# A change to a kernel

A Trainium2 kernel in Tile. Each change is traced through the code before it is run; then its result is given, and at the end why.

## The inputs

From the reference program:

~~~python
D_MODEL = 1024
BATCH = 1
SEQ = 512
DEPTH = 1
MEM_LEN = 256
CONV_W = D_MODEL
CONV_K = 3
SB_HEADS = 8
SB_HEAD_DIM = 128
SB_W = SB_HEADS * SB_HEAD_DIM
Q_BLOCK = 128
X_HEADS = 4
X_HEAD_DIM = D_MODEL // X_HEADS
D_FF = 2816
RMS_EPS = 1e-6
PROJ_SIZES = (CONV_W, CONV_W, CONV_W, SB_W, SB_W, SB_W, D_MODEL, D_MODEL)
kernel_name = 'hybrid_conv_stickbreak_macaron_layer'
_drawn_inputs = setup_inputs
def setup_inputs(seed: int = 0) -> dict:
    key = jax.random.key(seed)
    ks = jax.random.split(key, 21)
    f32 = jnp.float32
    def dense(k, shape):
        return jax.random.normal(k, shape, f32) * (shape[0] ** -0.5)
    def gain(k):
        return 1.0 + 0.01 * jax.random.normal(k, (D_MODEL,), f32)
    return {
        'x': jax.random.normal(ks[0], (BATCH, SEQ, D_MODEL), f32),
        'mem': jax.random.normal(ks[1], (BATCH, MEM_LEN, D_MODEL), f32),
        'g_ffn1': gain(ks[2]),
        'w_ffn1_gu': dense(ks[3], (D_MODEL, 2 * D_FF)),
        'w_ffn1_down': dense(ks[4], (D_FF, D_MODEL)),
        'g_mix': gain(ks[5]),
        'w_in': dense(ks[6], (D_MODEL, sum(PROJ_SIZES))),
        'b_gate': 0.01 * jax.random.normal(ks[7], (2 * D_MODEL,), f32),
        'conv_w': jax.random.normal(ks[8], (CONV_K, CONV_W), f32) * (CONV_K ** -0.5),
        'w_conv_out': dense(ks[9], (CONV_W, D_MODEL)),
        'w_attn_out': dense(ks[10], (SB_W, D_MODEL)),
        'w_o': dense(ks[11], (D_MODEL, D_MODEL)),
        'g_cross': gain(ks[12]),
        'g_mem': gain(ks[13]),
        'w_cq': dense(ks[14], (D_MODEL, D_MODEL)),
        'w_ckv': dense(ks[15], (D_MODEL, 2 * D_MODEL)),
        'w_co': dense(ks[16], (D_MODEL, D_MODEL)),
        'g_ffn2': gain(ks[17]),
        'w_ffn2_gu': dense(ks[18], (D_MODEL, 2 * D_FF)),
        'w_ffn2_down': dense(ks[19], (D_FF, D_MODEL)),
        'g_final': gain(ks[20]),
    }
def setup_inputs(seed=0):
    import zlib
    import numpy as np
    out = dict(_drawn_inputs(seed))
    spreads = {}
    factors = {'g_ffn1': 8.0,
     'g_mix': 6.147,
     'b_gate': 33.378,
     'g_cross': 64.0,
     'g_mem': 64.0,
     'g_ffn2': 64.0,
     'g_final': 34.837}
    for name, (base, spread) in spreads.items():
        noise = np.random.default_rng([zlib.crc32(name.encode()), seed]).standard_normal(out[name].shape)
        drawn = base * np.exp(spread * noise) if base else spread * noise
        out[name] = __import__('jax').numpy.asarray(drawn.astype(out[name].dtype))
    for name, factor in factors.items():
        out[name] = (out[name] * factor).astype(out[name].dtype)
    return out
~~~

## The kernel

This version passes the check below. Parts that the changes do not touch are left out, as marked.

~~~python
from contextlib import ExitStack, contextmanager
import concourse.bass as bass
import concourse.tile as tile
from concourse import mybir
from concourse._compat import with_exitstack
from concourse.masks import make_identity
F32 = mybir.dt.float32
F32R = mybir.dt.float32r
I32 = mybir.dt.int32
AF = mybir.ActivationFunctionType
ALU = mybir.AluOpType
AX = mybir.AxisListType
P = 128
S = 512
D = 1024
KC = D // P
M = 256
FF = 2816
FC = FF // P
HEADS = 8
XH = 4
EPS = 1e-6
G_FFN1, G_MIX, G_CROSS, G_MEM, G_FFN2 = (8 * i for i in range(5))
B_GC, B_GS = 40, 48
CW = 56
NCONST = 80
# ... lines 27 to 39 left out
WIDE = 1408
AHEAD = 2
UNITS_AHEAD, LOADS_AHEAD = 4, 5
@with_exitstack
def layer_kernel(ctx, tc, xt, xr, memt, consts, g_final, w_gu1, w_dn1, w_dt1, w_qk, w_v, w_cx, w_cb, w_gate,
                 w_mix, w_o, w_ck, w_cv, w_cq, w_co, w_gu2, w_dn2, w_dt2, out):
    nc = tc.nc
    cpool = ctx.enter_context(tc.tile_pool(name="cpool", bufs=1))
# ... lines 48 to 54 stand in the diff
            for name, n in bufs.items():
                pools[name] = s.enter_context(tc.tile_pool(name=nm(name), bufs=n, reuse_waits="tile"))
            yield
    names = {}
# ... lines 59 to 66 stand in the diff
        return psum.tile(list(shape), F32, tag="ps", name=nm("ps"))
    def zbank():
        return psum.tile([P, S], F32, tag="ps", name=nm("z"))
    cst = cpool.tile([P, NCONST], F32, name="cst")
    def col(base, i):
        return cst[:, base + i:base + i + 1]
    ident = cpool.tile([P, P], F32, name="ident")
    ones = cpool.tile([P, P], F32, name="ones")
    nc.gpsimd.memset(ones, 1.0)
# ... lines 76 to 78 left out
    for _ in range(8):
        nc.tensor.matmul(warm[:, :P], ones, ones, start=True, stop=True)
    make_identity(nc, ident)
    def mul(out_, a, b):
        nc.vector.tensor_tensor(out=out_, in0=a, in1=b, op=ALU.mult)
    def split_hi(hi, src, scale=None):
        if scale is None:
            nc.scalar.activation(hi, src, AF.Copy)
        else:
            nc.scalar.activation(hi, src, AF.Copy, scale=scale)
    def split_lo(lo, src, hi, scale=None):
        if scale is None:
            nc.vector.tensor_tensor(out=lo, in0=src, in1=hi.bitcast(F32), op=ALU.subtract)
# ... lines 92 to 100 stand in the diff
    def split_narrow(src, scale=None):
        t = act_tile(F32R)
        hi, lo = t[:, :M], t[:, M:]
        split_hi(hi, src, scale)
        split_lo(lo, src, hi, scale)
        return hi, lo
    def split_some(src, c):
        hi = act_tile(F32R)
        lo = act_tile(F32R)
# ... lines 110 to 112 left out
    def mm3(ps, wh, wl, xh, xl, first, last, **kw):
        nc.tensor.matmul(ps, wh, xh, start=first, stop=False, **kw)
        nc.tensor.matmul(ps, wh, xl, start=False, stop=False, **kw)
        nc.tensor.matmul(ps, wl, xh, start=False, stop=last, **kw)
    prog = []
    def step(fn, block=None, half=0, width=P):
        prog.append((fn, block, half, width))
    def run():
        order = [n for n, s in enumerate(prog) if s[1] is not None]
        blocks = []
        for n in order:
            if not any(b is prog[n][1] for b in blocks):
                blocks.append(prog[n][1])
# ... lines 126 to 146 stand in the diff
            while ready < min(want, len(order)):
                prepare(order[ready])
                ready += 1
            if block is None:
                fn()
            else:
                fn(*parts.pop(n))
                used += 1
        prog.clear()
    held = []
    def evacuate(fn):
        if held:
            held.append(fn)
        else:
            fn()
# ... lines 162 to 166 left out
        for fn in fns:
            fn()
    def tile_step(block, half, xs, evac, n=S, k0=0, ktot=KC, box=None):
        box = {} if box is None else box
        def fn(hi, lo):
            nk = hi.shape[1]
            if k0 == 0:
                box["ps"] = bank((P, n))
            ps = box["ps"]
            for k in range(nk):
                mm3(ps, hi[:, k, :], lo[:, k, :], *xs[k0 + k], k0 + k == 0, k0 + k == ktot - 1)
            if k0 + nk == ktot:
                evacuate(lambda: evac(ps))
        step(fn, block, half)
    def rows_steps(blocks, xs, ntok, evac):
        ps = {}
        for q in range(4):
            def fn(hi, lo, q=q):
                for t in range(ntok):
                    if q == 0:
                        ps[t] = bank()
                    c = slice(t * P, (t + 1) * P)
                    for k in range(2):
                        kk = 2 * q + k
                        xh, xl = xs[kk]
                        nc.tensor.matmul(ps[t], xh[:, c], hi[:, k, :], start=kk == 0, stop=False)
                        nc.tensor.matmul(ps[t], xh[:, c], lo[:, k, :], start=False, stop=False)
                        nc.tensor.matmul(ps[t], xl[:, c], hi[:, k, :], start=False, stop=kk == KC - 1)
                    if q == 3:
# ... lines 196 to 205 stand in the diff
            sq = self.square(h)
            if self.acc is None:
                self.acc = sq
            else:
                nc.vector.tensor_tensor(out=self.acc, in0=self.acc, in1=sq, op=ALU.add)
        def reduce(self, last=None):
            nt = self.n // P
            ps = zbank()
            parts = [self.acc] if last is None else [self.acc, last]
            for part in parts:
                for t in range(nt):
                    nc.tensor.matmul(ps[:, t:t + 1], part[:, t * P:(t + 1) * P], ones[:, 0:1],
                                     start=part is self.acc and t == 0, stop=part is parts[-1],
                                     skip_group_check=True)
            self.newton(ps[:, :nt])
        def newton(self, sums):
            nt = self.n // P
            v = spool.tile([P, nt], F32, tag="nv", name=nm("nv"))
            nc.vector.tensor_scalar(out=v, in0=sums, scalar1=1.0 / D, scalar2=EPS, op0=ALU.mult, op1=ALU.add)
            yi = spool.tile([P, nt], I32, tag="nyi", name=nm("nyi"))
            nc.vector.tensor_scalar(out=yi, in0=v.bitcast(I32), scalar1=1, scalar2=None,
                                    op0=ALU.logical_shift_right)
            y0 = spool.tile([P, nt], I32, tag="ny0", name=nm("ny0"))
            nc.vector.tensor_scalar(out=y0, in0=yi, scalar1=-1.0, scalar2=float(0x5F3759DF),
                                    op0=ALU.mult, op1=ALU.add)
            y = y0.bitcast(F32)
            for _ in range(3):
                a = spool.tile([P, nt], F32, tag="na", name=nm("na"))
                nc.vector.scalar_tensor_tensor(out=a, in0=y, scalar=-0.5, in1=y, op0=ALU.mult, op1=ALU.mult)
                b = spool.tile([P, nt], F32, tag="nb", name=nm("nb"))
                nc.vector.tensor_tensor(out=b, in0=a, in1=v, op=ALU.mult)
                y2 = spool.tile([P, nt], F32, tag="ny", name=nm("ny"), bufs=8)
                nc.vector.scalar_tensor_tensor(out=y2, in0=b, scalar=1.5, in1=y, op0=ALU.add, op1=ALU.mult)
                y = y2
            self.cols = y
        def diagonal(self):
            self.dg = act_tile(F32R), act_tile(F32R)
            for t in range(self.n // P):
                hi, lo = (d[:, t * P:(t + 1) * P] for d in self.dg)
# ... lines 245 to 261 left out
    class Unit:
        def __init__(self, fn, need=-1):
            self.fn, self.need, self.parts = fn, need, None
    class Plan:
        def __init__(self):
            self.steps, self.units, self.loads, self.loaded = [], [], [], 0
        def step(self, fn):
            self.steps.append((fn, None))
# ... lines 270 to 275 left out
        def start_loads(self, upto):
            while self.loaded < min(upto, len(self.loads)):
                self.loads[self.loaded]()
                self.loaded += 1
        def run(self):
            made = 0
            place = {id(u): n for n, u in enumerate(self.units)}
            for fn, last in self.steps:
                if last is not None:
                    while made < min(place[id(last)] + 1 + UNITS_AHEAD, len(self.units)):
                        x = self.units[made]
                        self.start_loads(x.need + 1 + LOADS_AHEAD)
                        x.parts = x.fn()
                        made += 1
# ... lines 290 to 302 stand in the diff
        EARLY = {1: ("x1", 1), 2: ("x2", None), 5: ("x1", "x3", "x1"), 3: ("x3", 1), 6: ("x1", "x1", "x2"),
                 7: ("x3", None), 4: ("x2", None)}
        LATE = {**EARLY, 2: ("x2", "x2", "x1"), 6: ("x1", None), 4: ("x1", None)}
        DMA_ONLY = {**EARLY, 5: ("x1", 2), 6: ("x1", 3), 4: ("x1", None)}
        def unit(self, i, u):
            tiles = [x for x in self.chain[i] if isinstance(x, str)]
            return self.plan.unit(lambda: self.make(i, u), max(self.at[x, u] for x in tiles))
# ... lines 310 to 317 stand in the diff
            if len(then) == 2:
                src, dst = (self.t[k, u] for k in then)
                nc.vector.tensor_tensor(out=dst, in0=dst, in1=src, op=ALU.add)
            elif then[0] is not None:
                nc.gpsimd.dma_start(out=x, in_=self.src[u][then[0]], accum_op=ALU.add)
            return [(hi[:, j:j + self.n], lo[:, j:j + self.n]) for j in range(0, m, self.n)]
    def mm_strassen(ps, sides, units, first, last, **kw):
        parts = [x for u in units for x in u.parts]
        for k, ((ah, al), (bh, bl)) in enumerate(zip(sides, parts)):
# ... lines 327 to 372 stand in the diff
            def evac(i, t, ps):
                t2 = t + 2
                plus, minus = ([c[:, x:x + 1] for x in range(4)] for c in (r.cols, negr))
                if i == 1:
                    copy(("g", t), ps, plus[t])
# ... lines 378 to 384 left out
                elif i == 6:
                    fused(a["u", t], ps, minus[t])
                    mul(a["g", t], a["g", t], a.pop(("u", t)))
                elif i == 7:
                    fused(a["u", t2], ps, minus[t2])
                elif i == 4:
                    copy(("g", t2), ps, plus[t2], AF.Silu)
# ... lines 392 to 398 stand in the diff
                    nc.tensor.transpose(out=ps[:, n * P:(n + 1) * P], in_=a["g", t][:, chunk * P:(chunk + 1) * P],
                                        identity=ident)
                nc.scalar.activation(e[:, 2 * c:2 * c + 2, :].rearrange("p k c -> p (k c)"), ps, AF.Copy)
            nc.vector.tensor_tensor(out=e[:, 4:7:2, :], in0=e[:, 1:4:2, :],
                                    in1=e[:, 0:1, :].to_broadcast([P, 2, 256]), op=ALU.subtract)
            nc.vector.tensor_tensor(out=e[:, 5, :], in0=e[:, 6, :], in1=e[:, 1, :], op=ALU.add)
            nc.vector.tensor_tensor(out=e[:, 7, :], in0=e[:, 5, :], in1=e[:, 2, :], op=ALU.subtract)
            nc.gpsimd.dma_start(out=spilled[:, :, place, :], in_=e[:, 1:, :])
        place, late, row = 0, None, 0
        for b, (_, n) in enumerate(BLOCKS):
# ... lines 409 to 415 stand in the diff
                    w.load(x, u)
# ... lines 417 to 424 stand in the diff
                if opens:
                    banks[name] = bank((P, n))
                ps = banks[name]
                sides = [tuple(x[:, k * 256 + t * P:k * 256 + (t + 1) * P] for x in parts[i]) for k in range(4)]
                mm_strassen(ps, sides, us, opens, True, skip_group_check=not opens)
                evac(i, t, ps)
            for p, i in enumerate(UP):
                if p in turns:
                    plan.step(turns[p])
                if b == 0:
                    plan.unit(lambda i=i: make_side(i), -1)
                us = [w.unit(i, u) for u in range(units)]
                for t in range(2):
                    plan.steps.append((lambda i=i, us=us, t=t, banks=banks, n=n, evac=evac:
                                       product(i, us, t, banks, n, evac), us[-1]))
            m = n // P // 2
            late = [lambda a=a, j=j, m=m, p=place + j: turn(a, j, m, p) for j in range(m)]
            place += m
        for job in late:
# ... lines 444 to 456 stand in the diff
                box["raw"] = side_tile(F32)[:, :m * 256]
                nc.sync.dma_start(out=box["raw"], in_=spilled[:, SIDE.index(i), a:a + m, :].rearrange("p n c -> p (n c)"))
            def make():
                sign = -1.0 if i == 6 else None
                hi, lo = (side_tile(F32R)[:, :m * 256] for _ in range(2))
                split_hi(hi, box["raw"], sign)
                split_lo(lo, box["raw"], hi, sign)
                return hi, lo
            return plan.unit(make, plan.load(load))
        def evac(i, t, ps):
# ... lines 467 to 474 stand in the diff
            if opens and a == 0:
                banks[name] = bank()
            ps = banks[name]
            sides = [tuple(x[:, k * 256 + t * P:k * 256 + (t + 1) * P] for x in sd.parts) for k in range(m)]
            mm_strassen(ps, sides, us, opens and a == 0, a + m == n, skip_group_check=not opens)
            if a + m == n:
                evac(i, t, ps)
        cuts = list(range(0, n, 4))
# ... lines 483 to 489 stand in the diff
            us = []
            for u in range(a // 2, (a + m + 1) // 2):
                for x, first in (("x1", 1), ("x3", 5), ("x2", 2)):
                    if i == first:
                        w.load(x, u)
# ... lines 495 to 548 stand in the diff
    negones = pools["c"].tile([P, P], F32R, name="negones")
    negtri = pools["c"].tile([P, P], F32R, name="negtri")
    nc.vector.tensor_scalar(out=ones_r, in0=ones, scalar1=1.0, scalar2=None, op0=ALU.mult)
    def late_constants():
# ... lines 553 to 565 left out
    def ev_q(hd, ps):
# ... lines 567 to 570 left out
    def ev_k(hd, ps):
# ... lines 572 to 574 left out
    qk_blocks = [w_qk[hd] for hd in range(HEADS)]
    def q_step(hd):
        tile_step(qk_blocks[hd], 0, xm, lambda ps: ev_q(hd, ps))
    def k_step(hd):
        tile_step(qk_blocks[hd], 1, xm, lambda ps: ev_k(hd, ps))
# ... lines 580 to 602 left out
        nc.scalar.activation(t, t, AF.Exp, scale=-1.0)
# ... lines 604 to 610 left out
        hi, lo = wide_tile(F32R), wide_tile(F32R)
# ... lines 612 to 623 left out
        t, sp, after = sps.pop(hd)
# ... lines 625 to 677 left out
    def ev_gate(m, j, ps, sig=True):
        t = act_tile()
        mul(t, ps, rm.row)
# ... lines 681 to 683 left out
    def sigmoid(m, j):
        nc.scalar.activation(gates[m, j], gates[m, j], AF.Sigmoid, bias=col((B_GC, B_GS)[j], m))
    gate_blocks = [w_gate[m] for m in range(KC)]
    def gate_step(m, j, sig=True):
# ... lines 688 to 695 stand in the diff
    values(0)
    cb_blocks = [w_cb[i] for i in range(KC // 2)]
    for hd in range(HEADS):
        late = hd < LATE
        step(lambda hd=hd: scores(hd))
        if hd < HEADS - 1:
            q_step(hd + 1)
            k_step(hd + 1)
# ... lines 704 to 707 left out
        tile_step(cx, 0, xm, ev_cc)
        step(lambda hd=hd: sticks(hd))
        tile_step(cx, 1, xm, lambda ps, hd=hd: ev_cx(hd, ps))
        tile_step(cb_blocks[hd // 2], hd % 2, xm, lambda ps, late=late: ev_cb(late, ps))
        step(lambda hd=hd, late=late: gather(hd, late))
        if hd == 3:
            values(1)
    step(lambda: (sigmoid(0, 0), sigmoid(0, 1)))
    def split_late(i):
        for lst in (ys, yc):
            lst[i] = split(lst[i])
    for m in range(1, KC):
        gate_step(m, 0)
        gate_step(m, 1)
        if m - 1 < LATE:
            step(lambda i=m - 1: split_late(i))
    mg = []
    def ev_conv_out(m, ps):
        mul(gates[m, 0], gates[m, 0], ps)
    def ev_attn_out(m, ps):
        g, f = gates.pop((m, 1)), gates.pop((m, 0))
        mul(g, g, ps)
        nc.vector.tensor_tensor(out=f, in0=f, in1=g, op=ALU.add)
        mg.append(split(f))
    for m in range(KC):
        block = w_mix[m]
        tile_step(block, 0, yc, lambda ps, m=m: ev_conv_out(m, ps))
        tile_step(block, 1, ys, lambda ps, m=m: ev_attn_out(m, ps))
# ... lines 736 to 753 stand in the diff
            tile_step(block, j, mg, lambda ps, m=2 * i + j: after_mixer(m, ps))
            if i == 0 and j == 0:
                step(load_mem)
            if i == 1 and j == 0:
                step(split_mem)
            if i == 3 and j == 0:
                step(rmem.reduce)
    step(hold)
# ... lines 762 to 772 left out
    for u in range(XH):
        block = w_ck[u]
# ... lines 775 to 787 left out
    def softmax(hd):
        for two in range(2):
# ... lines 790 to 807 left out
            for i in range(2):
                half = e[:, i * M:(i + 1) * M]
                nc.vector.tensor_scalar(out=half, in0=half, scalar1=rec[:, i:i + 1], scalar2=None, op0=ALU.mult)
                es[hd, 2 * two + i] = half
    def turn(hd):
        pt = [bank(), bank()]
        for t in range(4):
            for mc in range(2):
                nc.tensor.transpose(out=pt[mc][:, t * P:(t + 1) * P], in_=es[hd, t][:, mc * P:(mc + 1) * P],
                                    identity=ident)
# ... lines 818 to 838 left out
    step(lambda: mix(0))
    step(lambda: turn(1))
    step(lambda: softmax(2))
    cq_steps(3)
    step(lambda: mix(1))
    step(lambda: turn(2))
    step(lambda: softmax(3))
    cross_values(1)
# ... lines 847 to 853 stand in the diff
    for i in range(KC // 2):
        block = w_co[i]
# ... lines 856 to 904 stand in the diff
    return np.ascontiguousarray(
        w.reshape(k // P, P, n // 256, 2, P).transpose(2, 1, 3, 0, 4).reshape(n // 256, P, -1))
def _paired(a, b):
    import numpy as np
    k, n = a.shape
    both = np.stack([w.reshape(k // P, P, n // P, P).transpose(2, 1, 0, 3) for w in (a, b)], axis=2)
    return np.ascontiguousarray(both.reshape(n // P, P, -1))
# ... lines 912 to 914 left out
    for ks, (n, m) in ((k1, n1), (k1, n2), (k2, n2), (k2, n1)):
# ... lines 916 to 931 left out
def kernel(**inputs):
# ... lines 933 to 936 left out
    cb, cc, cx, q, k, v, gc, gs = (i["w_in"][:, D * n:D * (n + 1)] for n in range(8))
    def chan(a):
        return a.reshape(-1, P).T
    consts = np.concatenate(
        [chan(i[n]) for n in ("g_ffn1", "g_mix", "g_cross", "g_mem", "g_ffn2", "b_gate")]
        + [chan(i["conv_w"])], axis=1)
    dn1, dt1 = _down(i["w_ffn1_down"])
# ... lines 944 to 950 stand in the diff
        "w_gu1": _up(i["w_ffn1_gu"]),
        "w_dn1": dn1,
        "w_dt1": dt1,
        "w_qk": _paired(q, k),
# ... lines 955 to 970 left out
    for name, a in arrays.items():
        a = np.ascontiguousarray(a)
        feed[f"in_{name}"] = a
        args.append(nc.dram_tensor(f"in_{name}", a.shape, mybir.dt.from_np(a.dtype), kind="ExternalInput").ap())
    args.append(nc.dram_tensor("out_t", (S // P, P, D), F32, kind="ExternalOutput").ap())
# ... lines 976 to 979 left out
~~~

## The check

Each version is built for the chip and then run in the instruction-level simulator with its race detector on. The run must end, and the outputs must be finite and agree with the reference within bounds. A version can fail by a data race, a semaphore race, a deadlock, NaN or inf, wrong values, a read of memory that it has not written, or a refusal by the build. The simulator fills memory that was never written with NaN and refuses most reads of bytes that still belong to an earlier tile. Tile gives a tile its slot at its first write; tiles of one tag take their slots in the order in which the code first writes them, while other ready work may be reordered; a deadlock over slots is found when the kernel is built.

## Change 1, to the kernel above

~~~diff
--- before.py
+++ after.py
@@ -48,7 +48,13 @@
     spool = ctx.enter_context(tc.tile_pool(name="spool", bufs=4))
     psum = ctx.enter_context(tc.tile_pool(name="psum", bufs=8, space=bass.MemoryType.PSUM))
     dram = ctx.enter_context(tc.tile_pool(name="dram", bufs=1, space=bass.MemoryType.DRAM))
+    kept = ctx.enter_context(tc.tile_pool(name="kept", bufs=1))
+    KEPT = dict(x1=((P, 1024), 4), whi=((P, 1024), 3), wlo=((P, 1024), 3), E=((P, 4, S), 2), A=((P, S), 8),
+                first=((P, 1024), 2))
     pools = {}
+    def kept_tile(tag, dt=F32):
+        shape, n = KEPT[tag]
+        return kept.tile(list(shape), dt, tag=tag, name=nm(tag), bufs=n)
     @contextmanager
     def phase(**bufs):
         with ExitStack() as s:
@@ -59,8 +65,14 @@
     def nm(base):
         names[base] = names.get(base, 0) + 1
         return f"{base}{names[base]}"
-    def act_tile(dt=F32, shape=(P, S)):
-        return pools["a"].tile(list(shape), dt, tag="A", name=nm("a"))
+    def act_tile(dt=F32):
+        return pools["a"].tile([P, S], dt, tag="a", name=nm("a"))
+    def front():
+        out = [(kept_tile("A", F32R), kept_tile("A", F32R)) for _ in range(4)]
+        for _ in range(2):
+            t = kept_tile("E", F32R)
+            out += [(t[:, 0, :], t[:, 1, :]), (t[:, 2, :], t[:, 3, :])]
+        return out
     def wide_tile(dt=F32):
         return pools["a"].tile([P, WIDE], dt, tag="Z", name=nm("w"), bufs=3)
     def bank(shape=(P, S)):
@@ -92,9 +104,8 @@
         else:
             nc.vector.scalar_tensor_tensor(out=lo, in0=src, scalar=scale, in1=hi.bitcast(F32),
                                            op0=ALU.mult, op1=ALU.subtract)
-    def split(src, scale=None):
-        hi = act_tile(F32R)
-        lo = act_tile(F32R)
+    def split(src, scale=None, room=None):
+        hi, lo = room or (act_tile(F32R), act_tile(F32R))
         split_hi(hi, src, scale)
         split_lo(lo, src, hi, scale)
         return hi, lo
@@ -126,21 +137,21 @@
         raws, parts = [], {}
         def load():
             block = blocks[len(raws)]
-            raw = pools["w"].tile([P, 2048], F32, tag="raw", name=nm("raw"), bufs=2)
-            nc.sync.dma_start(out=raw[:, :block.shape[-1]], in_=block)
-            raws.append(raw)
+            raws.append([])
+            for half in range(2):
+                raw = kept_tile("x1")
+                nc.sync.dma_start(out=raw, in_=block[:, half * 1024:(half + 1) * 1024])
+                raws[-1].append(raw)
         def prepare(n):
             _, block, half, width = prog[n]
             at = next(i for i, b in enumerate(blocks) if b is block)
             while len(raws) < min(at + 2, len(blocks)):
                 load()
-            m = block.shape[-1] // 2
-            hi = pools["w"].tile([P, 1024], F32R, tag="whi", name=nm("whi"))
-            lo = pools["w"].tile([P, 1024], F32R, tag="wlo", name=nm("wlo"))
-            src = raws[at][:, half * m:(half + 1) * m]
-            split_hi(hi[:, :m], src)
-            split_lo(lo[:, :m], src, hi[:, :m])
-            parts[n] = tuple(t[:, :m].rearrange("p (k c) -> p k c", c=width) for t in (hi, lo))
+            hi, lo = kept_tile("whi", F32R), kept_tile("wlo", F32R)
+            src = raws[at][half]
+            split_hi(hi, src)
+            split_lo(lo, src, hi)
+            parts[n] = tuple(t.rearrange("p (k c) -> p k c", c=width) for t in (hi, lo))
         ready = used = 0
         for n, (fn, block, _, _) in enumerate(prog):
             want = 0 if n == 0 else used + 1 if block is None else used + 1 + AHEAD
@@ -196,10 +207,10 @@
                         evacuate(lambda t=t: evac(t, ps[t]))
             step(fn, blocks[q // 2], q % 2, 512)
     class Norm:
-        def __init__(self, n=S):
-            self.n, self.acc = n, None
+        def __init__(self, n=S, room=act_tile):
+            self.n, self.acc, self.room = n, None, room
         def square(self, h):
-            sq = act_tile()[:, :self.n]
+            sq = self.room()[:, :self.n]
             nc.scalar.activation(sq, h, AF.Square)
             return sq
         def add(self, h):
@@ -290,13 +301,12 @@
                 fn()
     class Weights:
         STARTS = {"x1": 0, "x2": 3, "x3": 2}
-        def __init__(self, plan, tiles, n, chain):
-            self.plan, self.src, self.n, self.t, self.at, self.chain = plan, tiles, n, {}, {}, chain
+        def __init__(self, plan, tiles, n, chain, tags):
+            self.plan, self.src, self.n, self.t, self.at, self.chain, self.tags = plan, tiles, n, {}, {}, chain, tags
             self.size = [q[0].shape[-1] for q in tiles]
         def load(self, x, u):
             def fn():
-                tag = x if u < 4 or x == "x2" else x + "b"
-                t = pools["w"].tile([P, 1024], F32, tag=tag, name=nm(x), bufs=xbufs[tag])[:, :self.size[u]]
+                t = weight_tile(self.tags[x] + ("b" if u >= 4 and x != "x2" else ""))[:, :self.size[u]]
                 nc.sync.dma_start(out=t, in_=self.src[u][self.STARTS[x]])
                 self.t[x, u] = t
             self.at[x, u] = self.plan.load(fn)
@@ -310,8 +320,8 @@
         def make(self, i, u):
             x, *then = self.chain[i]
             x = self.t[x, u]
-            hi, lo = (pools["w"].tile([P, 1024], F32R, tag=tag, name=nm(tag), bufs=xbufs["w"])
-                      for tag in ("whi", "wlo"))
+            parity["n"] += 1
+            hi, lo = (weight_tile(tag + ("" if parity["n"] % 5 < 3 else "b"), F32R) for tag in ("whi", "wlo"))
             m = self.size[u]
             split_hi(hi[:, :m], x)
             split_lo(lo[:, :m], x, hi[:, :m])
@@ -327,46 +337,61 @@
             nc.tensor.matmul(ps, ah, bh, start=first and k == 0, stop=False, **kw)
             nc.tensor.matmul(ps, ah, bl, start=False, stop=False, **kw)
             nc.tensor.matmul(ps, al, bh, start=False, stop=last and k == len(parts) - 1, **kw)
-    xbufs = dict(x1=4, x1b=2, x2=3, x3=4, x3b=2, w=5)
-    def up(g, r, w_gu, begin, norm):
+    xbufs = dict(x1b=2, x2=3, x3=4, x3b=2, whib=2, wlob=2)
+    parity = {"n": 0}
+    def weight_tile(tag, dt=F32):
+        if tag in KEPT:
+            return kept_tile(tag, dt)
+        return pools["w"].tile([P, 1024], dt, tag=tag, name=nm(tag), bufs=xbufs[tag])
+    def side_tile(dt=F32R):
+        return pools["s"].tile([P, 1024], dt, tag="side", name=nm("s"))
+    def up(g, r, w_gu, begin, source, norm):
         plan, parts = Plan(), {}
         spilled = dram.tile([P, 7, len(PAIRS), 256], F32, name=nm("spilled"))
         negr = spool.tile([P, 4], F32, tag="negr", name=nm("negr"))
         def half(t):
             return t.rearrange("p (k c) -> p k c", c=256)
         box = {}
-        def prepare():
-            x = [pools["e"].tile([P, 4, S], F32, tag="E", name=nm("x")) for _ in range(2)]
+        def operands():
+            x = box["x"] = [kept_tile("E") for _ in range(2)]
             box["a11"], box["a21"], box["a12"], box["a22"] = (x[k][:, :, s:s + 256] for k in range(2) for s in (0, 256))
-            for k in range(KC):
-                nc.scalar.activation(x[k // 4][:, k % 4, :], h[k], AF.Copy, scale=col(g, k))
-                if k == 3:
-                    make_side(1)
+            return x
+        def scale(ks):
+            for k in ks:
+                x = box["x"][k // 4][:, k % 4, :]
+                nc.scalar.activation(x, source[k] if source else x, AF.Copy, scale=col(g, k))
         def make_side(i):
-            if i in parts:
+            a11, a21, a12, a22 = (box[k] for k in ("a11", "a21", "a12", "a22"))
+            hi, lo = (kept_tile("first", F32R), kept_tile("first", F32R)) if i == 1 else (side_tile(), side_tile())
+            parts[i] = hi, lo
+            if i in (1, 2):
+                for k in range(4):
+                    x = source[4 * (i - 1) + k][:, :256] if source else box["x"][i - 1][:, k, :256]
+                    c, gain = slice(k * 256, (k + 1) * 256), col(g, 4 * (i - 1) + k)
+                    split_hi(hi[:, c], x, gain)
+                    split_lo(lo[:, c], x, hi[:, c], gain)
+                if i == 2:
+                    scale(range(KC))
                 return
-            a11, a21, a12, a22 = (box[k] for k in ("a11", "a21", "a12", "a22"))
             def sum_(out, a, b, op):
                 nc.gpsimd.tensor_tensor(out=out, in0=a, in1=b, op=op)
             if i == 5:
-                box["v"] = half(pools["w"].tile([P, 1024], F32, tag="wlo", name=nm("v"), bufs=xbufs["w"]))
+                box["v"] = half(weight_tile("wlob"))
                 sum_(box["v"], a22, a21, ALU.subtract)
                 sum_(a21, a11, a21, ALU.subtract)
                 sum_(a11, box["v"], a11, ALU.add)
                 sum_(a12, a11, a12, ALU.subtract)
-            src = {1: a11, 2: a12, 5: box.get("v"), 3: a12, 6: a11, 7: a21, 4: a22}[i]
+            src = {5: box.get("v"), 3: a12, 6: a11, 7: a21, 4: a22}[i]
             sign = -1.0 if i == 6 else None
-            hi, lo = (pools["s"].tile([P, 1024], F32R, tag="side", name=nm("s")) for _ in range(2))
             split_hi(half(hi), src, sign)
             split_lo(half(lo), src, half(hi), sign)
-            parts[i] = hi, lo
-            if i == 2:
+            if i == 5:
                 norm()
                 nc.vector.tensor_scalar(out=negr, in0=r.cols, scalar1=-1.0, scalar2=None, op0=ALU.mult)
         def evac_of(n):
             a = {}
             def copy(key, ps, scale, func=AF.Copy):
-                a[key] = act_tile()[:, :n]
+                a[key] = kept_tile("A")[:, :n]
                 nc.scalar.activation(a[key], ps, func, scale=scale)
             def fused(out, ps, scale):
                 nc.vector.scalar_tensor_tensor(out=out, in0=ps, scalar=scale, in1=out, op0=ALU.mult, op1=ALU.add)
@@ -392,7 +417,7 @@
                     mul(a["g", t2], a["g", t2], a.pop(("u", t2)))
             return a, evac
         def turn(a, j, m, place):
-            e = pools["e"].tile([P, 8, 256], F32, tag="E", name=nm("e"))
+            e = kept_tile("E").rearrange("p k (a c) -> p (k a) c", c=256)
             for c, (chunk, order) in enumerate(((j, (2, 3, 0, 1)), (j + m, (0, 1, 2, 3)))):
                 ps = bank()
                 for n, t in enumerate(order):
@@ -409,7 +434,8 @@
             per = 1024 // n
             units = 4 // per
             w = Weights(plan, [[w_gu[row + q * units + u] for q in range(4)] for u in range(units)], n,
-                        Weights.EARLY if b else Weights.DMA_ONLY)
+                        Weights.EARLY if b else Weights.DMA_ONLY,
+                        dict(x1="x2" if b == 1 else "x1", x2="x2" if b > 1 else "x1", x3="x3"))
             row += 4 * units
             for x in w.STARTS:
                 for u in range(units):
@@ -417,8 +443,7 @@
             a, evac = evac_of(n)
             turns = dict(zip((1, 2), late)) if late is not None else {}
             if b == 0:
-                plan.step(begin(plan))
-                plan.step(prepare)
+                plan.step(lambda: begin(plan, operands()))
             banks = {}
             def product(i, us, t, banks, n, evac):
                 opens, name = i in OPENS, (BANK[i], t)
@@ -444,13 +469,11 @@
             plan.step(job)
         plan.run()
         return spilled
-    def down(spilled, ht, w_dn, w_dt, before, done):
+    def down(spilled, res, w_dn, w_dt, before, done, between={}):
         plan, n = Plan(), len(PAIRS)
         tiles = [[w_dn[q * (n // 2) + u] for q in range(4)] for u in range(n // 2)] + [[w_dt[q] for q in range(4)]]
-        w = Weights(plan, tiles, 512, Weights.LATE)
+        w = Weights(plan, tiles, 512, Weights.LATE, dict(x1="x3", x2="x2", x3="x1"))
         banks = {}
-        def side_tile(dt):
-            return pools["s"].tile([P, 1024], dt, tag="side", name=nm("s"))
         def side(i, a, m):
             box = {}
             def load():
@@ -467,8 +490,9 @@
             t2 = t + 2
             tok, half, f = {1: (t, 0, 0.5), 2: (t, 0, 0.5), 5: (t2, 1, -0.5), 3: (t, 1, -0.5), 6: (t, 1, -0.5),
                             7: (t2, 1, -0.5), 4: (t2, 0, 0.5)}[i]
-            o = ht[:, tok, half * 512:(half + 1) * 512]
-            nc.vector.scalar_tensor_tensor(out=o, in0=ps, scalar=f, in1=o, op0=ALU.mult, op1=ALU.add)
+            o = res(tok, half)
+            nc.vector.scalar_tensor_tensor(out=o, in0=ps.rearrange("p (m c) -> p m c", c=P), scalar=f, in1=o,
+                                           op0=ALU.mult, op1=ALU.add)
             done(i, t)
         def product(i, sd, us, a, m, t):
             opens, name = i in OPENS, (BANK[i], t)
@@ -483,7 +507,7 @@
         order = [(i, a) for i in DOWN[:2] for a in cuts[:-1]] + [(i, cuts[-1]) for i in DOWN[:2]]
         order += [(i, a) for i in DOWN[2:] for a in cuts]
         for place, (i, a) in enumerate(order):
-            if place == 2:
+            if place == 0:
                 plan.step(before)
             m = min(a + 4, n) - a
             sd = side(i, a, m)
@@ -495,54 +519,75 @@
                 us.append(w.unit(i, u))
             for t in range(2):
                 plan.steps.append((lambda i=i, sd=sd, us=us, a=a, m=m, t=t: product(i, sd, us, a, m, t), us[-1]))
+            if (i, a) in between:
+                plan.step(between[i, a])
         plan.run()
-    h_all = cpool.tile([P, KC, S], F32, name="h")
-    h = [h_all[:, k, :] for k in range(KC)]
-    r1 = Norm()
-    xm, rm = [], Norm()
-    def load_x(plan):
-        def chunks(a, b):
-            nc.sync.dma_start(out=h_all[:, a:b, :], in_=xt[a:b].rearrange("k p s -> p k s"))
-        def fn():
-            chunks(0, 2)
-            nc.sync.dma_start(out=cst, in_=consts)
-            chunks(2, 4)
-            plan.start_loads(2)
-            chunks(4, 6)
-            chunks(6, 8)
-        return fn
+    h_all = cpool.tile([P, KC, S // P, P], F32, name="h")
+    h = [h_all[:, k].rearrange("p t c -> p (t c)") for k in range(KC)]
+    def residual(tok, half):
+        return h_all[:, 4 * half:4 * half + 4, tok, :]
+    def token(tok):
+        return h_all[:, :, tok, :]
+    r1, rm = Norm(), Norm()
+    xm, room = [None] * KC, []
+    def load_x(plan, x):
+        order = []
+        def start(fn):
+            if order:
+                with tc.issue_after(order[-1].ins):
+                    order.append(fn())
+            else:
+                order.append(fn())
+        def quarter(k, s_):
+            start(lambda: nc.sync.dma_start(out=x[k][:, :, s_:s_ + 256],
+                                            in_=xt[4 * k:4 * k + 4, :, s_:s_ + 256].rearrange("k p s -> p k s")))
+        nc.gpsimd.dma_start(out=cst, in_=consts)
+        quarter(0, 0)
+        plan.start_loads(2)
+        quarter(1, 0)
+        plan.start_loads(4)
+        quarter(0, 256)
+        quarter(1, 256)
+        plan.start_loads(6)
+        nc.sync.dma_start(out=h_all, in_=xr)
+    def squares_of(tok, sums):
+        sq = side_tile(F32)
+        nc.scalar.activation(sq.rearrange("p (k c) -> p k c", c=P), token(tok), AF.Square, accum_out=sums[:, tok:tok + 1])
     def norm1():
-        ps = zbank()
-        for k in range(KC):
-            sq = act_tile()
-            nc.scalar.activation(sq, h[k], AF.Square)
-            for t in range(4):
-                nc.tensor.matmul(ps[:, t:t + 1], sq[:, t * P:(t + 1) * P], ones[:, 0:1], start=k == 0 and t == 0,
-                                 stop=k == KC - 1, skip_group_check=True)
-        r1.newton(ps[:, :4])
-    with phase(s=14, w=1):
-        with phase(e=2, a=8):
-            spilled = up(G_FFN1, r1, w_gu1, load_x, norm1)
-        with phase(h=1, a=2):
-            ht = pools["h"].tile([P, S // P, D], F32, name="ht1")
-            nc.gpsimd.dma_start(out=ht, in_=xr.rearrange("t p d -> p t d"))
-            sums = spool.tile([P, 4], F32, name="sums1", bufs=1)
-            def squares(i, t):
-                tok = {2: t, 4: t + 2}.get(i)
-                if tok is not None:
-                    sq = pools["a"].tile([P, D], F32, tag="sq", name=nm("sq"))
-                    nc.scalar.activation(sq, ht[:, tok, :], AF.Square, accum_out=sums[:, tok:tok + 1])
-            down(spilled, ht, w_dn1, w_dt1, lambda: None, squares)
-            rm.newton(sums)
-            for m in range(KC):
-                ps = bank()
-                for t in range(4):
-                    nc.tensor.transpose(out=ps[:, t * P:(t + 1) * P], in_=ht[:, t, m * P:(m + 1) * P], identity=ident)
-                nc.scalar.activation(h[m], ps, AF.Copy)
-    mixer_pools = phase(w=3, a=61, c=1)
+        sums = spool.tile([P, 4], F32, tag="sums1", name="sums0", bufs=2)
+        for tok in range(4):
+            squares_of(tok, sums)
+        r1.newton(sums)
+    turned = {}
+    def turn_tokens(ms, ts):
+        for m in ms:
+            if m not in turned:
+                turned[m] = bank()
+        for t in ts:
+            for m in ms:
+                nc.tensor.transpose(out=turned[m][:, t * P:(t + 1) * P], in_=h_all[:, m, t, :], identity=ident)
+    def split_turned(ms):
+        for m in ms:
+            ps = turned.pop(m)
+            xm[m] = split(ps, col(G_MIX, m), room[(m + 4) % KC])
+            nc.scalar.activation(h[m], ps, AF.Copy)
+    with phase(s=12, w=1):
+        spilled = up(G_FFN1, r1, w_gu1, load_x, None, norm1)
+        sums = spool.tile([P, 4], F32, tag="sums1", name="sums1", bufs=2)
+        def squares(i, t):
+            tok = {2: t, 4: t + 2}.get(i)
+            if tok is not None:
+                squares_of(tok, sums)
+        def upper():
+            room.extend(front())
+            for m in range(4, KC):
+                turn_tokens([m], range(4))
+                split_turned([m])
+        down(spilled, residual, w_dn1, w_dt1, lambda: None, squares,
+             {(2, 8): upper, (4, 4): lambda: turn_tokens(range(4), (0, 1))})
+        rm.newton(sums)
+    mixer_pools = phase(a=43, c=1)
     mixer_pools.__enter__()
-    for m in range(KC):
-        xm.append(split(h[m], col(G_MIX, m)))
     fence = pools["c"].tile([P, S], F32, name="fence")
     ceil = pools["c"].tile([P, S], F32, name="ceil")
     ones_r = pools["c"].tile([P, P], F32R, name="ones_r")
@@ -688,8 +733,24 @@
         tile_step(gate_blocks[m], j, xm, lambda ps: ev_gate(m, j, ps, sig))
     LATE = 5
     step(hold)
-    q_step(0)
-    k_step(0)
+    first = {}
+    def first_part(j, ks, hi=None, lo=None):
+        if hi is not None:
+            first[j] = bank(), hi, lo
+        ps, hi, lo = first[j]
+        for k in ks:
+            mm3(ps, hi[:, k, :], lo[:, k, :], *xm[k], k == 4, k == 3)
+        if ks[0] == 0:
+            evacuate(lambda: (ev_q, ev_k)[j](0, ps))
+    step(lambda: turn_tokens(range(4), (2,)))
+    step(lambda hi, lo: first_part(0, range(4, KC), hi, lo), qk_blocks[0], 0)
+    def lower():
+        turn_tokens(range(4), (3,))
+        split_turned(range(4))
+    step(lower)
+    step(lambda hi, lo: first_part(1, range(4, KC), hi, lo), qk_blocks[0], 1)
+    step(lambda: first_part(0, range(4)))
+    step(lambda: first_part(1, range(4)))
     step(rm.spread_and_release)
     step(late_constants)
     step(lambda: mul(row2, rm.row, rm.row))
@@ -736,18 +797,23 @@
     xc, rc = [], Norm()
     def after_mixer(m, ps):
         nc.vector.tensor_tensor(out=h[m], in0=ps, in1=h[m], op=ALU.add)
-        xc.append(split(h[m], col(G_CROSS, m)))
+        if not xc:
+            room[:] = front()
+        xc.append(split(h[m], col(G_CROSS, m), room[m]))
         rc.add(h[m])
     mx, rmem = [], Norm(M)
     def load_mem():
-        t = pools["w"].tile([P, KC, M], F32, tag="raw", name=nm("raw"), bufs=2)
-        nc.sync.dma_start(out=t, in_=memt.rearrange("p (k c) -> p k c", c=M))
-        mx.append(t)
+        for half in range(2):
+            t = kept_tile("x1").rearrange("p (k c) -> p k c", c=M)
+            nc.sync.dma_start(out=t, in_=memt[:, half * 1024:(half + 1) * 1024].rearrange("p (k c) -> p k c", c=M))
+            mx.append(t)
     def split_mem():
-        t = mx.pop()
+        raw = list(mx)
+        mx.clear()
         for k in range(KC):
-            mx.append(split_narrow(t[:, k, :], col(G_MEM, k)))
-            rmem.add(t[:, k, :])
+            t = raw[k // 4][:, k % 4, :]
+            mx.append(split_narrow(t, col(G_MEM, k)))
+            rmem.add(t)
     for i in range(KC // 2):
         block = w_o[i]
         for j in range(2):
@@ -847,7 +913,7 @@
     step(lambda: turn(3))
     step(lambda: mix(2))
     step(lambda: mix(3))
-    rf = Norm()
+    rf = Norm(room=lambda: kept_tile("A"))
     def after_cross(m, ps):
         nc.vector.tensor_tensor(out=h[m], in0=ps, in1=h[m], op=ALU.add)
         rf.add(h[m])
@@ -856,49 +922,44 @@
         for j in range(2):
             tile_step(block, j, os_, lambda ps, m=2 * i + j: after_cross(m, ps))
     run()
-    rf.reduce()
     mixer_pools.__exit__(None, None, None)
-    with phase(s=14, w=1):
-        with phase(e=2, a=8):
-            spilled = up(G_FFN2, rf, w_gu2, lambda plan: lambda: None, lambda: None)
-        with phase(h=1, a=2):
-            ht = pools["h"].tile([P, S // P, D], F32, name="ht2")
-            gain = pools["h"].tile([P, D], F32, name="gain")
-            nc.sync.dma_start(out=gain, in_=g_final.partition_broadcast(P))
-            sums2 = spool.tile([P, 8], F32, name="sums2", bufs=1)
-            def turn_back():
+    with phase(s=12, w=1):
+        spilled = up(G_FFN2, rf, w_gu2, lambda plan, x: None, h, rf.reduce)
+        gain = kept_tile("E").rearrange("p k c -> p (k c)")[:, :D]
+        nc.sync.dma_start(out=gain, in_=g_final.partition_broadcast(P))
+        sums2 = spool.tile([P, 8], F32, name="sums2", bufs=1)
+        def turn_back():
+            for m in range(KC):
+                ps = bank()
                 for t in range(4):
-                    for half in range(2):
-                        ps = bank()
-                        for m in range(4):
-                            nc.tensor.transpose(out=ps[:, m * P:(m + 1) * P],
-                                                in_=h[4 * half + m][:, t * P:(t + 1) * P], identity=ident)
-                        nc.scalar.activation(ht[:, t, half * 512:(half + 1) * 512], ps, AF.Copy)
-            def squares2(i, t):
-                tok, half = {2: (t, 0), 3: (t, 1), 7: (t + 2, 1), 4: (t + 2, 0)}.get(i, (None, None))
-                if tok is None:
-                    return
-                sq = pools["a"].tile([P, 512], F32, tag="sq", name=nm("sq"))
-                nc.scalar.activation(sq, ht[:, tok, half * 512:(half + 1) * 512], AF.Square,
-                                     accum_out=sums2[:, 4 * half + tok:4 * half + tok + 1])
-                if i in (2, 4):
-                    finish(tok)
-            def finish(tok):
-                ro = Norm(P)
-                both = spool.tile([P, 1], F32, tag="both", name=nm("both"))
-                nc.vector.tensor_tensor(out=both, in0=sums2[:, tok:tok + 1], in1=sums2[:, 4 + tok:5 + tok], op=ALU.add)
-                ro.newton(both)
-                for half in (1, 0):
-                    c = slice(half * 512, (half + 1) * 512)
-                    o = ht[:, tok, c]
-                    if half:
-                        mul(o, o, gain[:, c])
-                        nc.scalar.activation(o, o, AF.Copy, scale=ro.cols)
-                    else:
-                        nc.vector.scalar_tensor_tensor(out=o, in0=o, scalar=ro.cols, in1=gain[:, c], op0=ALU.mult,
-                                                       op1=ALU.mult)
-                    nc.sync.dma_start(out=out[tok][:, c], in_=o)
-            down(spilled, ht, w_dn2, w_dt2, turn_back, squares2)
+                    nc.tensor.transpose(out=ps[:, t * P:(t + 1) * P], in_=h[m][:, t * P:(t + 1) * P],
+                                        identity=ident)
+                nc.scalar.activation(h[m], ps, AF.Copy)
+        def squares2(i, t):
+            tok, half = {2: (t, 0), 3: (t, 1), 7: (t + 2, 1), 4: (t + 2, 0)}.get(i, (None, None))
+            if tok is None:
+                return
+            sq = kept_tile("A")
+            nc.scalar.activation(sq.rearrange("p (k c) -> p k c", c=P), residual(tok, half), AF.Square,
+                                 accum_out=sums2[:, 4 * half + tok:4 * half + tok + 1])
+            if i in (2, 4):
+                finish(tok)
+        def finish(tok):
+            ro = Norm(P)
+            both = spool.tile([P, 1], F32, tag="both", name=nm("both"))
+            nc.vector.tensor_tensor(out=both, in0=sums2[:, tok:tok + 1], in1=sums2[:, 4 + tok:5 + tok], op=ALU.add)
+            ro.newton(both)
+            for half in (1, 0):
+                c = slice(half * 512, (half + 1) * 512)
+                o, gh = residual(tok, half), gain[:, c].rearrange("p (k c) -> p k c", c=P)
+                if half:
+                    mul(o, o, gh)
+                    nc.scalar.activation(o, o, AF.Copy, scale=ro.cols)
+                else:
+                    nc.vector.scalar_tensor_tensor(out=o, in0=o, scalar=ro.cols, in1=gh, op0=ALU.mult,
+                                                   op1=ALU.mult)
+                nc.sync.dma_start(out=out[tok][:, c].rearrange("p (k c) -> p k c", c=P), in_=o)
+        down(spilled, residual, w_dn2, w_dt2, turn_back, squares2)
 def _tiles(w):
     import numpy as np
     k, n = w.shape
@@ -944,7 +1005,7 @@
     dn2, dt2 = _down(i["w_ffn2_down"])
     arrays = {
         "xt": i["x"][0].T.reshape(KC, P, S),
-        "xr": i["x"][0].reshape(S // P, P, D),
+        "xr": i["x"][0].reshape(S // P, P, KC, P).transpose(1, 2, 0, 3),
         "memt": i["mem"][0].T.reshape(KC, P, M).transpose(1, 0, 2).reshape(P, KC * M),
         "consts": consts,
         "g_final": i["g_final"].reshape(1, D),
~~~

### Trace

1. The hunks, in order.
- New pool `kept` (x1 4, whi 3, wlo 3, E 2, A 8, first 2).
- `act_tile` loses its shape. `front()` makes eight hi/lo pairs from A and E. `split` takes `room`.
- `run()` loads 1024-wide halves into x1.
- `Norm` takes `room`.
- `Weights` takes tags; `parity` picks whi/wlo or whib/wlob.
- `up` takes `source`, scales in place, and calls `norm()` at side 5.
- `down` takes `res` and `between`.
- `h_all` becomes [P, 8, 4, 128], used both token-major and feature-major. `load_x` and `norm1` are rewritten; `turn_tokens`, `split_turned` and `upper` are new.
- The mixer pool drops to a=43. q and k of head 0 are split by contraction half. `load_mem` uses two x1 tiles. The final phase works in `h_all`. `xr` gets a new host layout.

2. Space in the FFN phases. Old: s 56 KiB, w 100 (x1 16, x1b 8, x2 12, x3 16, x3b 8, w 40), e 16, a 16, h 16, sum 204 KiB. New: kept 16+12+12+16+16+8 = 80, s 48, w 8+12+16+8+8+8 = 60, h 16, sum 204 KiB. Growth is one more `sums1` slot, 32 bytes: 204 KiB is 208896 bytes, and about 212,800 are usable. The constants are 320+512+512 = 1344 bytes and the printed spool tags about 1250, so roughly 1.3 KB stays free, less any unprinted tags. In the mixer, 80 + 86 + 16.5 + 16 and the printed constants of 5.5 give 204 KiB; the home of `row2` is left out, so that total cannot be formed.

3. Host layout. `reshape(S // P, P, KC, P).transpose(1, 2, 0, 3)` gives [p, kc, t, c] = x[t*128+p, kc*128+c]. `nc.sync.dma_start(out=h_all, in_=xr)` therefore makes `h_all` token-major: `token(tok)` is partition p = token, all 1024 features. `residual(tok, half)` is [P, 4, 128], matching `ps.rearrange("p (m c) -> p m c", c=P)`. The layout agrees.

4. Does `up` read x before it is written? `begin(plan, operands())` is a step without a unit, so it runs before the first make. For FFN1, `quarter` fills all four quarters. Side 1 reads x[0][:, k, :256] with gains 0..3, and side 2 reads x[1] with gains 4..7; then `scale(range(KC))` scales in place, ahead of side 5. For FFN2 the source is h, and `scale` is the first write of x. The names and bytes are defined, on the reading that UP begins 1, 2, 5 as the chains do.

5. Can the side slots jam with s=12? In `up`, six sides hold 12 and side 1 lies in `first`. `norm1`'s four squares come after side 5, when four slots are held; each is freed after its activation. In `down`, taking two weight units per place, making side p+2 sees parts p and p+1 (4), six raws with five ahead, and two new tiles: 12. After it, 6 parts and 5 raws leave one slot for a square. It fits exactly.

6. The `v` tile goes to `weight_tile("wlob")`, two slots. With two units per product in block 0, parity 3 and 4 put product 2's lo tiles there, so v waits for product 2. Does product 2 wait for v? Its sides and weights are split earlier, and PE needs no result of side 5 for it if its bank is its own. `BANK` is left out, but `down` adds the evacuations of 1 and 2 both into (t, 0) with +0.5, which would count product 1 twice if they shared a bank. Hence separate banks, and a delay rather than a cycle.

7. Weight tags. Block 0 puts x1 and x2 in the four x1 slots; block 1 swaps x1 into tag x2. A second block-2 x2 load waits for unit 6 of block 1 to release its slot, and that unit needs no later sync load. No cycle is seen. In `down`, u=4,5 go to x3b and x1b, two slots each.

8. Order of `down`. `LATE` has `2: ("x2", "x2", "x1")`, adding x2 into x1 after make 2, and `4: ("x1", None)` then reads that sum, so 2 precedes 4. `squares` takes whole token t at i=2, which needs (t, 1) from 3 and 6 already done. So 2 and 4 are late, with 4 last. Evacuation 4 writes (t+2, 0), the last piece of tokens 2 and 3.

9. What does `upper` do to `h_all` after (2, 8)? For m = 4..7, `turn_tokens([m], range(4))` transposes h_all[:, m, t, :] into a bank, which is complete data for half 1. Then `split_turned([m])` runs `nc.scalar.activation(h[m], ps, AF.Copy)`. `h[m]` is `h_all[:, k].rearrange("p t c -> p (t c)")`: the same bytes. From here h_all[:, 4:8] is feature-major: partition = feature, column = token.

10. Who reads those bytes token-major afterwards? After (4, 8), `done(4, t)` calls `squares`, with tok = t + 2 = 2, then 3. `squares_of` reads `token(tok)`, that is h_all[:, :, tok, :], all eight k.
- First trip, tok 2: k = 0..3 holds features 0..511 of token 256+p, correct.
- k = 4..7 now holds, on partition p, feature 128k+p over tokens 256..383.
- `accum_out=sums[:, 2:3]` adds 512 right squares and 512 foreign ones.
- tok 3 does the same with tokens 384..511.

Tokens 0 and 1 were summed at i=2, before `upper`, and are right.

11. Does anything repair the sums? `rm.newton(sums)` follows at once, and `rm` has no `add`. Tile's tracking orders the reads after the writes, so this is no race, and every byte is finite and written. Were 4 placed before 2 instead, `turn_tokens(range(4), (0, 1))` at (4, 4) would transpose tokens 0 and 1 without product 2: also wrong.

12. Size. The foreign half has a similar mean square but other samples: 512 roughly normal squares scatter by about 6%, so rms for tokens 256..511 is off by some percent, differently per token. `rm.cols` feeds the scale of q, k, values, conv and gates. The kernel carries hi/lo three-pass matmuls, aiming near fp32, so percent errors should exceed its bounds.

13. The remaining places. At (4, 4), four `turned` banks are opened beside the two or so product banks, within eight. `first_part` starts at k == 4 and stops at k == 3, and the lower half runs after `lower`: consistent. FFN2's `squares2` reads `residual(tok, half)` after `turn_back`, all token-major. `rf` squares in A reuse slots once xc is done.

14. Weighing. The stale-layout read in step 10 happens on every schedule, gives finite values and breaks no ordering rule. Unseen mixer space or slots could refuse or jam the build earlier, but nothing printed shows that. The forecast is wrong values, from the mixer norm of the last 256 tokens.

Verdict before the run: it gives wrong values (chance of passing: 7 in 100).

### Result

The version deadlocked.

~~~text
DeadlockException: Deadlock detected!
Tile a172_5809 (needed by I-5811, InstActivation from kernel.py::98) is waiting for a slot of tag 'a' of pool 'a1' (bufs=43); all of that tag's slots are held by a112_4898, a113_4899, a114_4915, a115_4916, a129_5162, a130_5163, a131_5179, a132_5180, a138_5259, a139_5290, a142_5414, a143_5415, a144_5431, a145_5432, a146_5470, a147_5502, a148_5505, a149_5506, a150_5509, a151_5510, a152_5546, a153_5578, a154_5581, a155_5582, a156_5585, a157_5586, a158_5622, a159_5654, a160_5657, a161_5658, a162_5661, a163_5662, a164_5698, a165_5730, a166_5733, a167_5734, a168_5737, a169_5738, a170_5774, a171_5806 [cut]
Tile whi139_5987 (needed by I-5989, InstActivation from kernel.py::98) is waiting for a slot of tag 'whi' of pool 'kept' (bufs=3); all of that tag's slots are held by whi136_5889, whi137_5921, whi138_5957.
Tile x197_6024 (needed by I-6025, InstDMACopy from kernel.py::143) is waiting for a slot of tag 'x1' of pool 'kept' (bufs=4); all of that tag's slots are held by x193_5887, x194_5953, x195_5955, x196_6022.
If the tiles on a line above must be live at the same time, raise bufs= for their tag or give some of them another tag.
  line 1037, in kernel: with tile.TileContext(nc) as tc:
~~~

## Trying a fix

Pool `a1`, tag `a`, 43 slots; its holder list is cut after 40. The 40 are twelve split tiles of heads 5 to 7, twelve gates (m = 0 to 5), sixteen split tiles of heads 0 to 3. The cut three are likely the unsplit `ys[4]`, `yc[4]` and `rm.row`. `a172_5809` opens `split_late(4)`. All gates and splits need 16 + 32 plus the row, 49. Before, `a=61` also held `xm`, whose 16 slots came back after the last gate matmul; `a=43` with `xm` in `kept` removed that relief. The whi139 and x197 lines follow. A repair must reuse those A and E slots: 43 cannot grow by 6 within SBUF. Step 10's fault also stands: `squares(4, t)` reads bytes that `upper` turned, so half sums are taken at 7 and 4.

~~~diff
--- before.py
+++ after.py
@@ -574,9 +574,12 @@
     with phase(s=12, w=1):
         spilled = up(G_FFN1, r1, w_gu1, load_x, None, norm1)
-        sums = spool.tile([P, 4], F32, tag="sums1", name="sums1", bufs=2)
+        sums = spool.tile([P, 8], F32, tag="sums1", name="sums1", bufs=2)
         def squares(i, t):
-            tok = {2: t, 4: t + 2}.get(i)
-            if tok is not None:
-                squares_of(tok, sums)
+            tok, half = {2: (t, 0), 3: (t, 1), 7: (t + 2, 1), 4: (t + 2, 0)}.get(i, (None, None))
+            if tok is None:
+                return
+            sq = side_tile(F32)[:, :512] if i == 4 else kept_tile("A")
+            nc.scalar.activation(sq.rearrange("p (k c) -> p k c", c=P), residual(tok, half), AF.Square,
+                                 accum_out=sums[:, 4 * half + tok:4 * half + tok + 1])
         def upper():
             room.extend(front())
@@ -586,5 +589,6 @@
         down(spilled, residual, w_dn1, w_dt1, lambda: None, squares,
              {(2, 8): upper, (4, 4): lambda: turn_tokens(range(4), (0, 1))})
-        rm.newton(sums)
+        nc.vector.tensor_tensor(out=sums[:, :4], in0=sums[:, :4], in1=sums[:, 4:], op=ALU.add)
+        rm.newton(sums[:, :4])
     mixer_pools = phase(a=43, c=1)
     mixer_pools.__enter__()
@@ -775,12 +779,17 @@
             values(1)
     step(lambda: (sigmoid(0, 0), sigmoid(0, 1)))
-    def split_late(i):
-        for lst in (ys, yc):
-            lst[i] = split(lst[i])
+    def split_late(i, rooms=(None, None)):
+        for lst, place in zip((ys, yc), rooms):
+            lst[i] = split(lst[i], room=place)
     for m in range(1, KC):
         gate_step(m, 0)
         gate_step(m, 1)
-        if m - 1 < LATE:
-            step(lambda i=m - 1: split_late(i))
+        if m == 1:
+            step(lambda: split_late(0))
+    def split_rest():
+        rooms = front()
+        for i in range(1, LATE):
+            split_late(i, (rooms.pop(), rooms.pop()))
+    step(split_rest)
     mg = []
     def ev_conv_out(m, ps):
~~~

Four late heads stay unsplit through the gates, so tag `a` peaks at 12 + 4 + 8 + 16 + 1 = 41. Their eight pairs then fill exactly the eight that `front()` gives once `xm` is released, and `xc` takes them after the w_mix matmuls. The half sums precede `upper`, with scratch in the idle A slots. The risk is the cross section, whose left-out lines may need more than 43 slots now that `xc` returns none to `a`; a pass is somewhat likelier than not. Chance of passing: 60 in 100.

The patched version passed the check.

The run confirms that the slots suffice, the cross section's included; it tests neither repair alone, and the patched version was not run on a chip. It cures the fault, and gives up four heads' late splits beside the gates. "A repair must reuse those A and E slots" is too strict: the 8 KiB of `first` are idle there too. "Need" 49 is a program-order total: last gates can wait in PSUM. "The half sums precede `upper`" fails at i = 4, whose scratch is a side tile. The row and `DOWN`'s order were guessed.

## Why change 1 failed

Once all slots of a tag are held, a further tile takes one only when a holder is released, and a wait whose release lies behind the waiting work itself is a cycle; the check's description and its message give the rule.

The second fault has its own rule: a sum that reads bytes in one layout must be taken before they are rewritten in another, or from a copy or a view that fits the new one. `h[m]` names the same bytes as `h_all[:, m]`, and ordering the accesses does not restore the old contents.

On a chip. The build stops while the instructions are being ordered, so no program exists and nothing reaches a chip.

The trace in hindsight. Step 2 fell short and step 14 went wrong. Step 2's byte counts hold, but it used `a=43` for bytes only, and step 14 let the mixer's slots go with "nothing printed shows that". No step counted the live tiles of tag "a". Comparing 61 − 16 = 45 with 43 was the quick warning, and it still left out that the `xm` slots used to come back.

Steps 9 to 11 hold on the printed code, with `DOWN` left out. No run shows that fault by itself: the first build stopped before any value, and the patched version mends both at once. Its size in step 12 was not run either. The verdict of wrong values missed because a deadlock at build precedes any value.

To carry over. When a change moves a group of tiles out of a shared tag and lowers `bufs` with it, count the tiles of that tag live at its fullest point, including slots the moved group used to give back. A byte total does not answer that.
